# A change to a kernel

A Trainium2 kernel in Tile. Each change is traced through the code before it is run; then its result is given, and at the end why.

## The inputs

From the reference program:

~~~python
D_MODEL = 1024
BATCH = 1
SEQ = 1024
DEPTH = 2
N_EVEN = (DEPTH + 1) // 2
N_ODD = DEPTH // 2
ALPHA = (2.0 * DEPTH) ** 0.25
BETA = (8.0 * DEPTH) ** -0.25
LN_EPS = 1e-5
CONV_DIM = D_MODEL // 2
CONV_WIDTH = 31
SGU_DIM = D_MODEL // 2
SGU_GROUPS = 4
SGU_GROUP_DIM = SGU_DIM // SGU_GROUPS
CHUNK = 128
AB_IN = 2 * CONV_DIM + 2 * SGU_DIM
AB_MIX = CONV_DIM + SGU_DIM
RWKV_HEAD = 64
RWKV_HEADS = D_MODEL // RWKV_HEAD
DECAY_LORA = 64
AAA_LORA = 64
GATE_LORA = 128
GN_EPS = 64e-5
FFN_HIDDEN = -(-8 * D_MODEL // (3 * 256)) * 256
kernel_name = 'hybrid_conv_sgu_rwkv7_deepnorm'
~~~

The reference program's inputs, by name, type and shape:

~~~text
x: float32 [1, 1024, 1024]
ab_w_in: float32 [1, 1024, 2048]
ab_b_in: float32 [1, 2048]
conv_w: float32 [1, 31, 1, 512]
conv_b: float32 [1, 512]
conv_norm_g: float32 [1, 512]
conv_norm_b: float32 [1, 512]
sgu_norm_g: float32 [1, 512]
sgu_norm_b: float32 [1, 512]
sgu_w: float32 [1, 4, 128, 128]
sgu_b: float32 [1, 4, 128]
ab_w_out: float32 [1, 1024, 1024]
ab_b_out: float32 [1, 1024]
rwkv_mu: float32 [1, 6, 1024]
rwkv_w_rkv: float32 [1, 3, 1024, 1024]
rwkv_w0: float32 [1, 1024]
rwkv_w_w1: float32 [1, 1024, 64]
rwkv_w_w2: float32 [1, 64, 1024]
rwkv_a0: float32 [1, 1024]
rwkv_a_w1: float32 [1, 1024, 64]
rwkv_a_w2: float32 [1, 64, 1024]
rwkv_g_w1: float32 [1, 1024, 128]
rwkv_g_w2: float32 [1, 128, 1024]
rwkv_k_k: float32 [1, 1024]
rwkv_k_a: float32 [1, 1024]
rwkv_r_k: float32 [1, 16, 64]
rwkv_ln_g: float32 [1, 1024]
rwkv_ln_b: float32 [1, 1024]
rwkv_w_out: float32 [1, 1024, 1024]
ffn_w_in: float32 [2, 1024, 5632]
ffn_w_out: float32 [2, 2816, 1024]
ln_mix_g: float32 [2, 1024]
ln_mix_b: float32 [2, 1024]
ln_ffn_g: float32 [2, 1024]
ln_ffn_b: float32 [2, 1024]
~~~

## The kernel

This version passes the check below. Parts that the changes do not touch are left out, as marked.

~~~python
from contextlib import ExitStack
import itertools
import math
import concourse.bass as bass
import concourse.tile as tile
from concourse import mybir
from concourse.masks import make_identity
F32 = mybir.dt.float32
F32R = mybir.dt.float32r
F16 = mybir.dt.float16
U8 = mybir.dt.uint8
U32 = mybir.dt.uint32
AF = mybir.ActivationFunctionType
ALU = mybir.AluOpType
PSUM = bass.MemoryType.PSUM
DRAM = bass.MemoryType.DRAM
P = 128
D = 1024
T = 1024
KT = 8
TH = 512
HID = 2816
NHT = HID // P
TAPS = 31
ALPHA = 4.0 ** 0.25
LN_EPS = 1e-5
GN_EPS = 64e-5
CDEC = math.exp(-0.5)
NH = 16
COLS = [("b_in", 12), ("conv_w", TAPS), ("conv_wp", 4 * 32), ("conv_b", 4), ("cn_g", 4), ("cn_b", 4),
        ("mu", 48), ("w0", 8), ("a0", 8), ("k_k", 8), ("k_a", 8), ("r_k", 8),
        ("mix0_g", 8), ("mix0_b", 8), ("ffn0_g", 8), ("ffn0_b", 8), ("mix1_g", 8), ("mix1_b", 8)]
COFF = {}
_o = 0
for _n, _c in COLS:
    COFF[_n] = _o
    _o += _c
NCOLS = _o
ROWS = ["ab_b_out", "mix0_g", "mix0_b", "ffn0_g", "ffn0_b", "mix1_g", "mix1_b", "ffn1_g", "ffn1_b",
        "rln_g", "rln_b"]
HROWS = ["b_v", "sn_g", "sn_b", "sgu_b"]
class Ctx:
    pass
def f(ap):
    return ap.bitcast(F32)
SLOT = 1056
N_ARENA, N_W, N_RAW, N_T = 33, 9, 4, 8
NB_A, NB_B, NB_C = 3, 3, 2
FIRST = 7
LN_A = {3: (0,), 4: (1,), 5: (2,), 6: (3,)}
JP = 4
KEEP = 6
BANKS = "bbbaaacc"
HG = 4
INV = 1
YLATE = 0
ORDER = "CIPCDIPICICCEIPDIEDPPICIPICICIPCI"
SCAN_EARLY = 32
E_EARLY, E_LOAD, E_TURN, E_PER, E_LN = 2, (175, 153, 140, 29), 33, 1, 1
CONV_DVE = (0,)
CONV_PE = (1, 2, 3)
CONV_B = 1
PUMP = dict(dve=5)
TB = 8
def build(tc, xT, xtok, w_ab, w_abv, w_abo, cols, rows, hrows, sguw, f_in, f_out, w_r, w_k, w_v, w_o,
          l_w1, l_a1, l_g1, l_w2, l_a2, l_g2, out, dbg=None):
    nc = tc.nc
    c = Ctx()
    c.tc, c.nc = tc, nc
    c.first_loads = None
    with ExitStack() as es:
        setup(c, es, rows, hrows)
        dram = es.enter_context(tc.tile_pool(name="dram", bufs=1, space=DRAM))
        xres = dram.tile([T, D], F32, name="xres")
        scr = {n: dram.tile([8, P, 8, P], F32, name=f"scr_{n}") for n in ("R", "K", "KN", "KA", "SW")}
        scrv = dram.tile([T, D], F32, name="scr_v")
        scry = dram.tile([T, D], F32, name="scr_y")
        def show(n, tiles):
            if dbg is not None and n in dbg:
                for i, a in enumerate(tiles):
                    nc.sync.dma_start(dbg[n][i * P:(i + 1) * P, :], a)
        res = [dram.tile([T, D], F32, name=f"res{i}") for i in range(2)]
        hscr = dram.tile([NHT, P, T], F32, name="scr_h")
        xc = phase_a(c, xT, xtok, w_ab, w_abv, w_abo, sguw, cols, res[0])
        def masks():
            c.scan = scan_const(c)
        x1 = ffn(c, 0, xc, f_in, f_out, "mix0", "ffn0", res[0], hscr, fp32_out=True, spill=xres, aside=masks)
        if dbg is not None and "b" in dbg:
            nc.sync.dma_start(dbg["b"], xres)
        scan = phase_d(c, scr, scrv, scry, l_g2)
        phase_c(c, x1, scr, scrv, w_r, w_k, w_v, l_w1, l_a1, l_g1, l_w2, l_a2, scan)
        if dbg is not None and "R" in dbg:
            for n in scr:
                nc.sync.dma_start(dbg[n], scr[n])
            nc.sync.dma_start(dbg["V"], scrv)
        xc = phase_e(c, scry, xres, w_o, scan, res[1])
        if dbg is not None and "Y" in dbg:
            nc.sync.dma_start(dbg["Y"], scry)
        ffn(c, 1, xc, f_in, f_out, "mix1", "ffn1", res[1], hscr, final=out)
def setup(c, es, rows, hrows):
    nc, tc = c.nc, c.tc
    const = es.enter_context(tc.tile_pool(name="const", bufs=1))
    c.pool = es.enter_context(tc.tile_pool(name="arena", bufs=1))
    c.psum = es.enter_context(tc.tile_pool(name="psum", bufs=1, space=PSUM))
    c.const = const
    colt = const.tile([P, NCOLS], F32, name="colt")
    c.colt = colt
    c.col = lambda n, i=0: colt[:, COFF[n] + i:COFF[n] + i + 1]
    c.colr = lambda n, i, k: colt[:, COFF[n] + i:COFF[n] + i + k]
    c.row = lambda n: rows[ROWS.index(n):ROWS.index(n) + 1, :]
    c.hrow = lambda n: hrows[HROWS.index(n):HROWS.index(n) + 1, :]
    c.ident = const.tile([P, P], F32, name="ident")
    make_identity(nc, c.ident)
    c.mhalf = const.tile([P, 64], F32, name="mhalf")
    nc.vector.memset(c.mhalf, -0.5)
def big(c, name, dtype=F32, cols=1024):
    t = c.pool.tile([P, SLOT * 4 // mybir.dt.size(dtype)], dtype, name=name, tag="big", bufs=N_ARENA)
    return t[:, 0:cols]
def tmp(c, name, dtype=F32):
    return c.pool.tile([P, 512], dtype, name=name, tag="t", bufs=N_T)
def small(c, shape, name, tag, bufs=4):
    return c.pool.tile(shape, F32, name=name, tag=tag, bufs=bufs)
def bank(c, which, name, shape=None, dtype=F32):
    return c.psum.tile(shape or [P, 512], dtype, name=name, tag="ps" + which,
                       bufs=dict(a=NB_A, b=NB_B, c=NB_C)[which])
def bcast_row(c, row_ap, n, name):
    t = c.pool.tile([P, 1024], F32, name=name, tag="row", bufs=2)
    c.nc.sync.dma_start(t[:, 0:n], row_ap[:, 0:n].to_broadcast([P, n]))
    return t
def raw_load(c, src, n=1024):
    raw = c.pool.tile([P, 1024], F32, name="wraw", tag="wraw", bufs=N_RAW)
    d = c.nc.sync.dma_start(raw[:, 0:n], src)
    if c.first_loads:
        after(c, d, c.first_loads)
    return raw
def load_unit(c, src, arena=False, lo_eng=None):
    nc = c.nc
    raw = raw_load(c, src)
    if arena:
        hi, lo = big(c, "whi", F32R), big(c, "wlo", F32R)
    else:
        hi = c.pool.tile([P, 1024], F32R, name="whi", tag="w", bufs=N_W)
        lo = c.pool.tile([P, 1024], F32R, name="wlo", tag="w", bufs=N_W)
    nc.scalar.copy(hi, raw)
    (lo_eng or nc.vector).tensor_tensor(lo, raw, f(hi), op=ALU.subtract)
    return hi, lo
def split(c, hi, lo, src, on_act=True, eng=None):
    nc = c.nc
    if on_act:
        nc.scalar.copy(hi, src)
    else:
        nc.vector.tensor_copy(hi, src)
    return (eng or nc.vector).tensor_tensor(lo, src, f(hi), op=ALU.subtract)
def pace(c, ins):
    return after(c, ins, c.last_mm)
def after(c, ins, dep):
    c.tc.add_manual_dep(ins.ins, dep.ins.name, mybir.DependencyInfo(
        mybir.DependencyClass.NoSync, mybir.DependencyReason.SCHED_ONLY), reason="pace")
    return ins
def act_half(c, name):
    r = []
    for q in range(4):
        hi = big(c, f"{name}h", F32R).rearrange("p (k t) -> p k t", k=2)
        lo = big(c, f"{name}l", F32R).rearrange("p (k t) -> p k t", k=2)
        r.append((hi, lo))
    return r
def mm3(c, ps, lhs, rhs, start, stop, ls, rs):
    nc = c.nc
    (ah, al), (bh, bl) = lhs, rhs
    nc.tensor.matmul(ps, ls(ah), rs(bh), start=start, stop=False)
    nc.tensor.matmul(ps, ls(ah), rs(bl), start=False, stop=False)
    c.last_mm = nc.tensor.matmul(ps, ls(al), rs(bh), start=False, stop=stop)
def proj_T(c, ps, unit, xs, m=P):
    for k in range(KT):
        mm3(c, ps, unit, xs[k // 2], k == 0, k == KT - 1, lambda w: w[:, k * m:(k + 1) * m],
            lambda a: a[:, k % 2, 0:TH])
def proj_tok(c, ps, units, xs, t, turn=None):
    for k in range(KT):
        mm3(c, ps, xs[k // 2], units[k // 2], k == 0, k == KT - 1, lambda a: a[:, k % 2, t * P:(t + 1) * P],
            lambda w: w[:, (k % 2) * 512:(k % 2) * 512 + 512])
        if turn:
            turn(k)
def norm_stats(c, n):
    return small(c, [P, n // 512, 6], "bst", f"bst{n // 512}")
def norm(c, dst, src, n, st=None, shift=False):
    nc = c.nc
    if st is None:
        st = norm_stats(c, n)
        for i in range(n // 512):
            nc.vector.bn_stats(st[:, i, :], src[:, i * 512:(i + 1) * 512])
    mv = small(c, [P, 2], "bmv", "bmv")
    nc.vector.bn_aggr(mv, st)
# ... lines 193 to 195 left out
    c.last_pow = nc.gpsimd.tensor_tensor(r, ve, c.mhalf[:, 0:1], op=ALU.pow)
    if dst is None and not shift:
        return mv[:, 0:1], r
    nb = small(c, [P, 1], "nb", "nb")
    nc.vector.scalar_tensor_tensor(nb, mv[:, 0:1], -1.0, r, op0=ALU.mult, op1=ALU.mult)
    if dst is None:
        return nb, r
    nc.scalar.activation(dst, src, AF.Identity, bias=nb, scale=r)
def ln_to_T(c, acc, tt, gname, dest, norms, fp32_out=False, st=None):
    nc = c.nc
    norm(c, acc, acc, D, st)
    nc.sync.dma_start(norms[tt * P:(tt + 1) * P, :], acc)
    h, col = tt // 4, (tt % 4) * P
    if not fp32_out:
        xt = dest.x[tt] = big(c, "xt").rearrange("p (k t) -> p k t", k=KT)
    for q in range(2):
        pt = bank(c, "b", "pt", [P, 4, P])
        for j in range(4):
            nc.tensor.transpose(pt[:, j, :], acc[:, (q * 4 + j) * P:(q * 4 + j + 1) * P], c.ident)
        for j in range(4):
            k = q * 4 + j
            d = dest[h][k // 2][:, k % 2, 1 + col:1 + col + P] if fp32_out else xt[:, k, :]
            if j % 2 == 0:
                nc.vector.tensor_scalar(d, pt[:, j, :], c.col(gname + "_g", k), c.col(gname + "_b", k),
                                        op0=ALU.mult, op1=ALU.add)
            else:
                nc.scalar.activation(d, pt[:, j, :], AF.Identity, bias=c.col(gname + "_b", k),
                                     scale=c.col(gname + "_g", k))
        if not fp32_out and h == 0:
            dest.put(c, ("11", "21")[q], tt, xt[:, q * 4:q * 4 + 4, :])
class Seven:
    def __init__(self):
        self.x, self.B = [None] * 8, {}
    def put(self, c, name, t, src):
        if name not in self.B:
            self.B[name] = [tuple(big(c, "xc" + e, F32R).rearrange("p (k t) -> p k t", k=2) for e in "hl")
                            for _ in range(2)]
        s = slice(t % 4 * P, t % 4 * P + P)
        for e, (hi, lo) in enumerate(self.B[name]):
            split(c, hi[:, :, s], lo[:, :, s], src[:, 2 * e:2 * e + 2, :])
    def combine(self, c):
        sub = lambda d, a, b: c.nc.vector.tensor_tensor(d, a, b, op=ALU.subtract)
        x11, x21 = [x[:, 0:4, :] for x in self.x[0:4]], [x[:, 4:8, :] for x in self.x[0:4]]
        x12, x22 = [x[:, 0:4, :] for x in self.x[4:8]], [x[:, 4:8, :] for x in self.x[4:8]]
        for t in range(4):
            t2 = tmp(c, "t2").rearrange("p (k t) -> p k t", k=4)
            sub(x11[t], x12[t], x11[t])
            sub(t2, x22[t], x11[t])
            self.put(c, "t2", t, t2)
            sub(x21[t], x21[t], t2)
        for t in range(4):
            self.put(c, "t1", t, x11[t])
        for t in range(4):
            sub(x12[t], x22[t], x12[t])
            self.put(c, "t3", t, x12[t])
        for name, x in (("t4", x21), ("22", x22)):
            for t in range(4):
                self.put(c, name, t, x[t])
def ln_gain(c, x, rows):
    c.nc.gpsimd.tensor_tensor(x, x, rows[0], op=ALU.mult)
    c.nc.gpsimd.tensor_tensor(x, x, rows[1], op=ALU.add)
def ln_rows(c, name):
    return bcast_row(c, c.row(name + "_g"), D, "g_row"), bcast_row(c, c.row(name + "_b"), D, "b_row")
def phase_a(c, xT, xtok, w_ab, w_abv, w_abo, sguw, cols, res):
    nc = c.nc
    xs, loads = [], []
    def load_x(h, qs=range(4)):
        if len(xs) <= h:
            xs.append(act_half(c, "x"))
        for q in qs:
            raw = big(c, "xraw")
            loads.append(nc.sync.dma_start(raw, xT[h, :, q * 1024:(q + 1) * 1024]))
            if len(loads) > 1:
                after(c, loads[-1], loads[-2])
            split(c, xs[h][q][0], xs[h][q][1], raw.rearrange("p (k t) -> p k t", k=2))
    yin = [None] * 4
    consts = {}
    def load_consts():
        ca, cb, cc = big(c, "ca"), big(c, "cb"), big(c, "cc")
        for d, n in ((ca[:, 0:512], "b_v"), (ca[:, 512:], "sn_g"), (cb[:, 0:512], "sn_b"), (cb[:, 512:], "sgu_b")):
            nc.sync.dma_start(d, c.hrow(n).to_broadcast([P, 512]))
            consts[n] = d
        wsT = cc[:, 0:512].rearrange("p (g t) -> p g t", g=4)
        nc.sync.dma_start(wsT, sguw)
        nc.gpsimd.affine_select(wsT, wsT, pattern=[[0, 4], [1, P]], compare_op=ALU.is_ge, fill=0.0, base=0,
                                channel_multiplier=-1)
        consts["wsT"] = wsT
    acc = [None] * 8
    queue, co = {}, []
    def pump(n=None):
        for k, g in list(queue.items()):
            for _ in range(n or PUMP[k]):
                if next(g, "end") == "end":
                    del queue[k]
                    break
    ready = set()
    done = {(j, h): False for j in range(4) for h in range(2)}
    def drain(h):
        while not all(done[j, h] for j in range(4)):
            pump(1)
    def in_proj():
        for j in range(4):
            if j == 0:
# ... lines 299 to 304 left out
                c.first_loads = loads[FIRST]
            else:
                wv, wg = load_unit(c, w_ab[j]), load_unit(c, w_ab[4 + j])
            for h in range(2):
# ... lines 309 to 312 left out
                proj_T(c, pg, wg, xs[h])
                sg = tmp(c, "sg")
                nc.scalar.activation(sg, pg, AF.Sigmoid, bias=c.col("b_in", 4 + j))
                if j == h == 0:
                    co.extend([[big(c, "co").rearrange("p (k t) -> p k t", k=2) for _ in range(2)] for _ in range(2)])
                    queue.update(dve=conv_dve())
                    nc.vector.tensor_tensor(same, c.ident[:, 0:32], c.ident[:, 32:64], op=ALU.add)
                    nc.vector.tensor_tensor(same, same, c.ident[:, 64:96], op=ALU.add)
                    nc.vector.tensor_tensor(same, same, c.ident[:, 96:128], op=ALU.add)
                if h == 0:
                    yin[j] = big(c, "yin", cols=30 + T + 2)
                    nc.vector.memset(yin[j][:, 0:30], 0.0)
                    nc.vector.memset(yin[j][:, 30 + T:], 0.0)
                nc.vector.scalar_tensor_tensor(yin[j][:, 30 + h * TH:30 + (h + 1) * TH], pv, c.col("b_in", j), sg,
                                               op0=ALU.add, op1=ALU.mult)
                ready.add((j, h))
                pump()
            if j in CONV_PE:
                shifted(j)
            if j - 1 in CONV_PE:
                conv_pe(j - 1)
    same = c.const.tile([P, 32], F32, name="same")
    Y, Wd = {}, {}
    def shifted(j):
        Y[j] = [big(c, "ysh", cols=1052) for _ in range(4)]
        for g in range(4):
            for s_ in range(4):
                nc.sync.dma_start(Y[j][g][32 * s_:32 * s_ + 32, :], yin[j][32 * g:32 * g + 32, s_:s_ + 1052])
        w = small(c, [P, 32], "wtap", "wtap", 2)
        nc.vector.tensor_copy(w, c.colr("conv_wp", j * 32, 32))
        nc.vector.memset(w[96:128, 28:32], 0.0)
        Wd[j] = c.pool.tile([P, 1024], F32, name="wdiag", tag="row", bufs=2)
        nc.vector.tensor_tensor(Wd[j].rearrange("p (b c) -> p b c", c=32), w.unsqueeze(2).to_broadcast([P, 32, 32]),
                                same.unsqueeze(1).to_broadcast([P, 32, 32]), op=ALU.mult)
    def conv_pe(j):
        for h in range(2):
            p = bank(c, "c", "pcv")
            for b in range(TB):
                for g in range(4):
                    c.last_mm = nc.tensor.matmul(
                        p[32 * g:32 * g + 32, :], Wd[j][:, b * P + 32 * g:b * P + 32 * g + 32],
                        Y[j][g][:, h * TH + 4 * b:h * TH + 4 * b + TH], start=b == 0, stop=b == TB - 1,
                        skip_group_check=True)
            nc.scalar.activation(co[h][j // 2][:, j % 2, :], p, AF.Identity, bias=c.col("conv_b", j))
            done[j, h] = True
    def u_proj(j):
        wu = first_u if j == 0 else load_unit(c, w_ab[8 + j])
        for h in range(2):
            pu = bank(c, "a", "pu")
            proj_T(c, pu, wu, xs[h])
            if j == h == 0:
                v_mix(7, v)
            g = tmp(c, "ug")
            nc.scalar.activation(g, pu, AF.Gelu_apprx_tanh, bias=c.col("b_in", 8 + j))
            z = u[h][j // 2][:, j % 2, :]
            nc.vector.tensor_tensor(z, z, g, op=ALU.mult)
            pump()
        if j % 2 == 1:
            for h in range(2):
                split(c, yz[h][2 + j // 2][0], yz[h][2 + j // 2][1], u[h][j // 2])
    def v_proj(tt, units, v):
        p = bank(c, "a", "pvv")
        proj_tok(c, p, units, xs[tt // 4], tt % 4)
        v[tt] = tmp(c, "v")
        nc.vector.tensor_tensor(v[tt], p, consts["b_v"], op=ALU.add)
        nc.scalar.activation(v[tt], v[tt], AF.Gelu_apprx_tanh)
        mean, r = norm(c, None, v[tt], 512)
        nc.vector.scalar_tensor_tensor(v[tt], v[tt], mean, consts["sn_g"], op0=ALU.subtract, op1=ALU.mult)
        nc.vector.scalar_tensor_tensor(v[tt], v[tt], r, consts["sn_b"], op0=ALU.mult, op1=ALU.add)
    def v_mix(tt, v):
        h, t = tt // 4, tt % 4
        p = bank(c, "c", "psv", [P, 4, P])
        for g in range(4):
            nc.tensor.matmul(p[:, g, :], v[tt][:, g * P:(g + 1) * P], consts["wsT"][:, g, :], start=True, stop=True)
        for e in range(2):
            nc.vector.tensor_tensor(u[h][e][:, :, t * P:(t + 1) * P], p[:, 2 * e:2 * e + 2, :],
                                    consts["sgu_b"].rearrange("p (g t) -> p g t", g=4)[:, 2 * e:2 * e + 2, :],
                                    op=ALU.add)
    def taps(j, h):
        return (co[h][j // 2][:, j % 2, :], lambda i: yin[j][:, h * TH + i:h * TH + i + TH],
                lambda i: c.col("conv_w", j * TAPS + i), c.col("conv_b", j))
    def conv_dve():
        for j, h in itertools.product(CONV_DVE, range(2)):
            while (j, h) not in ready:
                yield
            o, src, w, b = taps(j, h)
            pace(c, nc.vector.tensor_scalar(o, src(0), w(0), b, op0=ALU.mult, op1=ALU.add))
            for i in range(1, TAPS):
                yield
                pace(c, nc.vector.scalar_tensor_tensor(o, src(i), w(i), o, op0=ALU.mult, op1=ALU.add))
            done[j, h] = True
            yield
    def conv_norm(tt):
        h, t = tt // 4, tt % 4
        pt = bank(c, "b", "ct", [P, 4, P])
        for j in range(4):
            nc.tensor.transpose(pt[:, j, :], co[h][j // 2][:, j % 2, t * P:(t + 1) * P], c.ident)
        nb, r = norm(c, None, pt.rearrange("p j t -> p (j t)"), 512, shift=True)
        for e in range(2):
            nc.scalar.activation(co[h][e][:, :, t * P:(t + 1) * P], pt[:, 2 * e:2 * e + 2, :], AF.Identity, bias=nb,
                                 scale=r)
    def conv_act(tt):
        h, t = tt // 4, tt % 4
        p2 = bank(c, "b", "ct2", [P, 4, P])
        for j in range(4):
            nc.tensor.transpose(p2[:, j, :], co[h][j // 2][:, j % 2, t * P:(t + 1) * P], c.ident)
        ys = tmp(c, "ys").rearrange("p (j t) -> p j t", j=4)
        for j in range(4):
            nc.scalar.activation(ys[:, j, :], p2[:, j, :], AF.Silu, bias=c.col("cn_b", j), scale=c.col("cn_g", j))
        for e in range(2):
            hi, lo = yz[h][e]
            split(c, hi[:, :, t * P:(t + 1) * P], lo[:, :, t * P:(t + 1) * P], ys[:, 2 * e:2 * e + 2, :])
    xc = Seven()
    def ln(tt):
        ln_to_T(c, acc[tt], tt, "mix0", xc, res)
# ... lines 428 to 432 left out
    for tt in range(8):
# ... lines 434 to 470 left out
    for tt in range(8):
# ... lines 472 to 482 left out
    for tt in range(4, 8):
        ln(tt)
    return xc
def ffn(c, layer, xc, f_in, f_out, before, lnname, res, hscr, fp32_out=False, final=None, spill=None, aside=None):
    nc = c.nc
    def block(src):
        t_ = c.pool.tile([P, 1024], F32R, name="wb", tag="w", bufs=N_W)
        hi, lo = t_[:, 0:512], t_[:, 512:1024]
        split(c, hi, lo, src)
        return hi, lo
    def prod(ps, w, name, start=False):
        for k in range(4):
            (ah, al), (bh, bl) = w, xc.B[name][k // 2]
            for i, (a_, b_) in enumerate(((ah, bh), (ah, bl), (al, bh))):
                c.last_mm = nc.tensor.matmul(ps, a_[:, k * P:(k + 1) * P], b_[:, k % 2, :],
                                             start=start and k == i == 0, stop=False, skip_group_check=True)
    done = {}
    def first(j, raw):
        keep_ = big(c, "p1")
        p1, sg = keep_[:, 0:512], keep_[:, 512:1024]
        px = bank(c, "a", "px")
        prod(px, block(raw[:, 0:512]), "11", True)
        nc.scalar.copy(p1, px)
        yield
        prod(px, block(raw[:, 512:1024]), "21")
        nc.scalar.activation(sg, px, AF.Silu)
        done[j] = p1, sg
        yield
    def hidden(j):
        raw, rup = raw_load(c, f_in[layer, 2 * j]), raw_load(c, f_in[layer, 2 * j + 1])
        half = None
        if j not in done:
            half = first(j, raw)
            next(half)
        a11, a12, a21, a22 = raw[:, 0:512], raw[:, 512:1024], rup[:, 0:512], rup[:, 512:1024]
        sums = [c.pool.tile([P, 1024], F32, name="sums", tag="row", bufs=2) for _ in range(2)]
        s1, s3, s2, s4 = [t_[:, e * 512:(e + 1) * 512] for t_ in sums for e in range(2)]
        nc.vector.tensor_tensor(s1, a21, a22, op=ALU.add)
        nc.vector.tensor_tensor(s2, s1, a11, op=ALU.subtract)
        nc.vector.tensor_tensor(s3, a11, a21, op=ALU.subtract)
        nc.vector.tensor_tensor(s4, a12, s2, op=ALU.subtract)
        py, pz = bank(c, "b", "py"), bank(c, "c", "pz")
        prod(py, block(s2), "t2", True)
        if half is None:
            p1 = done[j][0]
            u2 = tmp(c, "u2")
            nc.vector.tensor_tensor(u2, py, p1, op=ALU.add)
            prod(pz, block(s1), "t1", True)
            prod(py, block(s3), "t3")
        u3 = tmp(c, "u3")
        if half is not None:
            prod(pz, block(s1), "t1", True)
            next(half)
            p1 = done[j][0]
            u2 = tmp(c, "u2")
            nc.vector.tensor_tensor(u2, py, p1, op=ALU.add)
            prod(py, block(s3), "t3")
        p1, sg = done.pop(j)
        hf = big(c, "hf")
        nc.vector.tensor_tensor(u3, py, p1, op=ALU.add)
        nc.vector.tensor_tensor(u3, pz, u3, op=ALU.add)
        prod(py, block(a22), "t4")
        up = tmp(c, "up")
        nc.vector.tensor_tensor(up, py, p1, op=ALU.add)
        nc.vector.tensor_tensor(hf[:, 0:512], up, sg, op=ALU.mult)
        prod(pz, block(s4), "22")
        nc.vector.tensor_tensor(u2, pz, u2, op=ALU.add)
        nc.scalar.activation(u2, u2, AF.Silu)
        nc.vector.tensor_tensor(hf[:, 512:1024], u3, u2, op=ALU.mult)
        nc.sync.dma_start(hscr[j], hf)
    acc, dest, kept = [None] * 8, [], {}
    def load_hidden(i):
        raw = raw_load(c, hscr[i])
        hi, lo = big(c, "hh", F32R), big(c, "hl", F32R)
        split(c, hi, lo, raw)
        return hi, lo
    def down(n):
# ... lines 560 to 562 left out
        def mm(tt, i, hs, w):
            if i == 0:
                ps[tt] = bank(c, BANKS[tt], "pd")
            mm3(c, ps[tt], hs, w, i == 0, i == NHT - 1, lambda y: y[:, tt * P:(tt + 1) * P], lambda w_: w_)
            if i == NHT - 1:
                if n == 0:
                    st[tt] = norm_stats(c, D)
                nc.vector.scalar_tensor_tensor(acc[tt][:, s], acc[tt][:, s], ALPHA, ps[tt], op0=ALU.mult, op1=ALU.add)
                nc.vector.bn_stats(st[tt][:, n, :], acc[tt][:, s])
        def load(i):
            hs = kept[i] if i in kept else load_hidden(i)
            if n == 0 and i in tail:
                kept[i] = hs
            return hs, block(raw_load(c, f_out[layer, i][:, s], 512)[:, 0:512])
# ... lines 577 to 585 left out
        if n:
            ops = [load(i) for i in tail]
            for tt in range(8):
                for i, (hs, w) in zip(tail, ops):
                    mm(tt, i, hs, w)
                if final is not None:
                    ln_out(tt)
                elif tt > 1:
# ... lines 594 to 598 left out
    def ln_out(tt):
        a, rows_ = acc[tt], slice(tt * P, (tt + 1) * P)
        mean, r = norm(c, None, a, D, st[tt])
        if tt < 7:
            nb = small(c, [P, 1], "nb", "nb")
            nc.vector.scalar_tensor_tensor(nb, mean, -1.0, r, op0=ALU.mult, op1=ALU.mult)
        for n in range(2):
            s = slice(n * 512, (n + 1) * 512)
            if n == 0 and tt < 7:
                nc.scalar.activation(a[:, s], a[:, s], AF.Identity, bias=nb, scale=r)
                nc.gpsimd.tensor_tensor(a[:, s], a[:, s], g_row[:, s], op=ALU.mult)
                nc.gpsimd.tensor_tensor(a[:, s], a[:, s], b_row[:, s], op=ALU.add)
            else:
                nc.vector.scalar_tensor_tensor(a[:, s], a[:, s], mean, g_row[:, s], op0=ALU.subtract, op1=ALU.mult)
                nc.vector.scalar_tensor_tensor(a[:, s], a[:, s], r, b_row[:, s], op0=ALU.mult, op1=ALU.add)
            (nc.sync if n else nc.scalar).dma_start(final[rows_, s], a[:, s])
    def ln(tt):
        a = acc[tt]
        if tt % 4 == 0:
            if fp32_out:
                dest.append([big(c, "x1", cols=1056).rearrange("p (k t) -> p k t", k=2) for _ in range(4)])
                for q in range(4):
                    first = dest[-1][q][:, :, 0:1]
                    if tt == 0:
                        nc.vector.memset(first, 0.0)
                    else:
                        nc.vector.tensor_copy(first, dest[0][q][:, :, TH:TH + 1])
            else:
                dest.append(act_half(c, "xf"))
        ln_to_T(c, a, tt, lnname, dest, spill, fp32_out=fp32_out, st=st[tt])
    for j in range(JP):
        for _ in first(j, raw_load(c, f_in[layer, 2 * j])):
            pass
        if j == 0:
            xc.combine(c)
    for j in range(NHT):
        hidden(j)
        if j == 1 and aside:
            aside()
    rows_ = ln_rows(c, before)
    down(0)
    if final is not None:
        g_row, b_row = ln_rows(c, lnname)
    down(1)
    return dest
def phase_c(c, x1, scr, scrv, w_r, w_k, w_v, l_w1, l_a1, l_g1, l_w2, l_a2, scan):
    nc = c.nc
    sel2 = c.scan.sel2
    ghid = c.ghid = [big(c, f"ghid{i}", F32R) for i in range(2)]
    def spill(n, k, h, src):
        dst = scr[n][4 * h:4 * h + 4, :, k, :].rearrange("c p t -> p c t")
        nc.sync.dma_start(dst, src.rearrange("p (c t) -> p c t", c=4))
    c.omu = c.const.tile([P, 48], F32, name="omu")
    nc.vector.tensor_scalar(c.omu, c.colr("mu", 0, 48), -1.0, 1.0, op0=ALU.mult, op1=ALU.add)
    jobs = []
    def add(gen, steps):
        jobs.append([gen, steps])
    def step(left=1):
        n = -(-sum(j[1] for j in jobs) // (left + 1))
        for _ in range(n):
            if next(jobs[0][0], "end") == "end":
                assert jobs[0][1] == 1
            jobs[0][1] -= 1
            if not jobs[0][1]:
                jobs.pop(0)
    def flush():
        while jobs:
            step(0)
    def mix(h, i, r):
        for k in range(KT):
            if k % 2 == 0:
                r.append((big(c, "xih", F32R).rearrange("p (k t) -> p k t", k=2),
                          big(c, "xil", F32R).rearrange("p (k t) -> p k t", k=2)))
            x = x1[h][k // 2][:, k % 2, :]
            t_ = tmp(c, "xit")
            nc.scalar.activation(t_, x[:, 0:TH], AF.Copy, scale=c.col("mu", i * 8 + k))
            hi, lo = r[k // 2]
            nc.vector.scalar_tensor_tensor(t_, x[:, 1:1 + TH], c.omu[:, i * 8 + k:i * 8 + k + 1], t_, op0=ALU.mult,
# ... lines 677 to 680 left out
    def heavy(h, i):
        r = []
        add(mix(h, i, r), KT)
        return r
    def light(h, i, src, m, func, out):
        pair = m == 64
        def steps():
            r = []
            if pair:
                u = c.pool.tile([P, 1024], F32R, name="whl", tag="w", bufs=N_W).rearrange("p (k e m) -> p k e m", k=KT, e=2)
# ... lines 691 to 695 left out
            def mm(k):
                if pair:
                    nc.tensor.matmul(p, u[:, k].rearrange("p e m -> p (e m)"), r[k // 2][0][:, k % 2, 0:TH],
                                     start=k == 0, stop=k == KT - 1, skip_group_check=True)
                    nc.tensor.matmul(p[0:m, :], u[:, k, 0, :], r[k // 2][1][:, k % 2, 0:TH],
                                     start=False, stop=k == KT - 1, skip_group_check=True)
                else:
                    mm3(c, p[0:m, :], u, r[k // 2], k == 0, k == KT - 1, lambda w: w[:, k * m:(k + 1) * m],
                        lambda a: a[:, k % 2, 0:TH])
# ... lines 705 to 723 left out
    def unit2(src):
        raw = raw_load(c, src)
        u = c.pool.tile([P, 1024], F32R, name="whl", tag="w", bufs=N_W)
        nc.scalar.copy(u, raw)
        nc.vector.tensor_tensor(u[64:], raw[64:], f(u[64:]), op=ALU.subtract)
        return u
    def lora2(u, hid, k):
        p = bank(c, "c", "pl")
        s = slice(k * P, (k + 1) * P)
        nc.tensor.matmul(p, u[:, s], hid[0], start=True, stop=False)
        c.last_mm = nc.tensor.matmul(p, u[0:64, s], hid[1], start=False, stop=True)
        return p
    def low_rank(h):
        hid = []
        for n in range(2):
            t_ = c.pool.tile([P, 1024], F32R, name="hid", tag="row", bufs=2)
            hid.append((t_[:, 0:512], t_[0:64, 512:1024]))
        light(h, 1, l_w1, 64, AF.Tanh, hid[0])
        add(w_steps(h, hid[0]), KT)
        light(h, 4, l_a1, 64, None, hid[1])
        return hid[1]
    def w_steps(h, hw):
        uw = unit2(l_w2)
        for k in range(KT):
            p = lora2(uw, hw, k)
            sw = sp()
            nc.scalar.activation(sw, p, AF.Sigmoid, bias=c.col("w0", k))
            spill("SW", k, h, sw)
            if k < KT - 1:
                yield
    def gate(h):
        light(h, 5, l_g1, P, AF.Sigmoid, [g[:, h * TH:(h + 1) * TH] for g in ghid])
# ... lines 756 to 805 left out
    def do_r(h, xi, rest=None):
        for k in range(KT):
            p = bank(c, "a", "pr")
            proj_T(c, p, load_unit(c, w_r[k]), xi)
            r = sp()
            nc.scalar.copy(r, p)
            spill("R", k, h, r)
            if rest and k == 0:
                rest()
            step(KT - 1 - k)
    def do_v(h, xi, rest=None, turn=None):
        for n in range(2):
            units = [load_unit(c, w_v[n, q]) for q in range(4)]
            for t in range(4):
# ... lines 820 to 824 left out
                nc.sync.dma_start(scrv[tt * P:(tt + 1) * P, n * 512:(n + 1) * 512], v)
                if rest and n == t == 0:
                    rest()
                step(7 - n * 4 - t)
# ... lines 829 to 845 left out
    turns = itertools.islice(scan, SCAN_EARLY)
    do_v(1, xv, turn=lambda k: k % 2 and next(turns, None))
def level_view(ap, m, second):
    v = ap.rearrange("p h (b e m) -> p h b e m", e=2, m=m)
    return v[:, :, :, 1 if second else 0, :]
def scan_const(c):
    nc, const = c.nc, c.const
    s = Ctx()
    PR = HG // 2
    s.sel2 = const.tile([P, 2], F32, name="sel2")
    nc.gpsimd.memset(s.sel2, 1.0)
    nc.gpsimd.affine_select(s.sel2, s.sel2, pattern=[[-64, 2]], compare_op=ALU.is_ge, fill=0.0, base=0,
                            channel_multiplier=1)
    nc.gpsimd.affine_select(s.sel2, s.sel2, pattern=[[64, 2]], compare_op=ALU.is_ge, fill=0.0, base=63,
                            channel_multiplier=-1)
    s.ident16 = const.tile([P, P], F16, name="ident16")
    nc.vector.tensor_copy(s.ident16, c.ident)
    s.rst = const.tile([P, PR, P], F32, name="rst")
    nc.vector.memset(s.rst, 1.0)
    nc.vector.memset(s.rst[:, :, 0:1], 0.0)
    s.mA = const.tile([P, 4, P], U8, name="mA")
    mtmp = lambda n: c.pool.tile([P, 1024], F32, name="mtmp", tag="row", bufs=2)[:, 0:n]
    ta = mtmp(512).rearrange("p (a t) -> p a t", a=4)
    nc.gpsimd.memset(ta, 1.0)
    for i in range(4):
        nc.gpsimd.affine_select(ta[:, i, :], ta[:, i, :], pattern=[[1, P]], compare_op=ALU.is_ge, fill=0.0,
                                base=-(i % 2), channel_multiplier=-1)
    nc.gpsimd.tensor_copy(s.mA, ta)
    s.mT, s.mTT = {}, {}
    m = 1
    while m < P:
        nb = P // (2 * m)
        for which in (0, 1):
            t_ = mtmp(P)
            nc.gpsimd.memset(t_, 1.0)
            v = t_.rearrange("p (b e m) -> p b e m", e=2, m=m)
            lo_, hi_ = (-m, 2 * m - 1) if which == 0 else (0, m - 1)
            nc.gpsimd.affine_select(v, v, pattern=[[-2 * m, nb], [0, 2], [0, m]], compare_op=ALU.is_ge,
                                    fill=0.0, base=lo_, channel_multiplier=1)
            nc.gpsimd.affine_select(v, v, pattern=[[2 * m, nb], [0, 2], [0, m]], compare_op=ALU.is_ge,
                                    fill=0.0, base=hi_, channel_multiplier=-1)
            nc.gpsimd.memset(v[:, :, 1 - which, :], 0.0)
            d = const.tile([P, HG, 64], U8, name=f"mk{m}_{which}")
            nc.gpsimd.tensor_copy(d.rearrange("p h (b m) -> p h b m", m=m),
                                  v[:, :, which, :].unsqueeze(1).to_broadcast([P, HG, nb, m]))
            (s.mTT if which else s.mT)[m] = d
        m *= 2
    s.rkb = const.tile([P, 8, 2], F32, name="rkb")
    nc.vector.memset(s.rkb, 0.0)
    nc.vector.tensor_copy(s.rkb[0:64, :, 0], c.colr("r_k", 0, 8)[0:64, :])
    nc.vector.tensor_copy(s.rkb[64:128, :, 1], c.colr("r_k", 0, 8)[64:128, :])
    return s
class Ring:
    def __init__(self, c, name, n, count, dtype=F32):
        self.bufs, self.i = [], 0
        per = SLOT * 4 // mybir.dt.size(dtype) // n
        while len(self.bufs) < count:
            t = big(c, name, dtype, cols=per * n)
            for k in range(min(per, count - len(self.bufs))):
                self.bufs.append(t[:, k * n:(k + 1) * n])
    def __call__(self):
        r = self.bufs[self.i % len(self.bufs)]
        self.i += 1
        return r
def phase_d(c, scr, scrv, scry, l_g2):
    nc, tc, sc = c.nc, c.tc, c.scan
    NG = NH // HG
    PR = HG // 2
    W = PR * P
    NA = INV + 2
    A4 = lambda a: a.rearrange("p (a t) -> p a t", a=4)
    A2 = lambda a: a.rearrange("p (a t) -> p a t", a=PR)
    AH = lambda a: a.rearrange("p (h t) -> p h t", h=HG)
    flat = lambda a: a.rearrange("p a b -> p (a b)")
    ghid, R1 = c.ghid, {}
    def rings(plan, n, dtype=F32):
        pool, at = Ring(c, plan[0][0], n, sum(k for _, k in plan), dtype).bufs, 0
        for name, k in plan:
            r = Ring.__new__(Ring)
            r.bufs, r.i = pool[at:at + k], 0
            at += k
            R1[name] = r
# ... lines 928 to 938 left out
    at = [big(c, "AT") for _ in range(NA * HG // 2)]
    AT = [[A4(at[(b * HG + h) // 2][:, (h % 2) * 512:(h % 2) * 512 + 512]) for h in range(HG)] for b in range(NA)]
    for i, t_ in enumerate(at):
# ... lines 942 to 948 left out
    S = [None] * NG
    fresh = [True]
    def keep(ins):
        if fresh[0]:
            pace(c, ins)
        fresh[0] = False
        c.last_mm = ins
    def mm(*a, **k):
        keep(nc.tensor.matmul(*a, **k))
    def tr(*a):
        keep(nc.tensor.transpose(*a))
# ... lines 960 to 1032 left out
        for nm, src in (("ktm", u.kt), ("btm", u.bt)):
# ... lines 1034 to 1052 left out
    def inverse(u):
        L, Tm, Tt = u.L, u.Tm, u.Tt
        v4 = lambda a, m: a.rearrange("p h (b m) -> p h b m", m=m)
        for m in (2, 4, 8, 16, 32, 64):
            G = AH(R1["G"]())
# ... lines 1058 to 1077 left out
    def chain(u, nxt):
        g, ch = u.g, u.ch
        A, S0 = u.AT, S[g]
# ... lines 1081 to 1083 left out
        def add(name, p, l, r):
            mm(p, l, r, start=name not in begun, stop=False, skip_group_check=True)
            begun.add(name)
        def tri(name, p, a, x):
            for e in range(2):
                r = slice(e * 64, e * 64 + 64)
                mm(p[r], a[:, r], x, start=(name, e) not in begun and name not in begun, stop=False,
                   skip_group_check=True)
                begun.add((name, e))
        def outer(name, p, a, x):
            for h in range(HG):
                e, k = h % 2, h // 2
                r = slice(e * 64, e * 64 + 64)
                mm(p[r, k, :], a[:, k, r], hs(x, h), start=(name, e) not in begun, stop=False, skip_group_check=True)
                begun.add((name, e))
# ... lines 1099 to 1123 left out
        U = R1["U"]()
        nc.scalar.copy(U, p1)
        yield
        py = bank(c, "a", "py")[:, 0:W]
# ... lines 1128 to 1178 left out
    def through(gen):
        for _ in gen:
            pass
# ... lines 1182 to 1186 left out
    def store(u):
        nc.sync.dma_start(scry[u.ch * P:(u.ch + 1) * P, u.g * W:(u.g + 1) * W], u.y)
# ... lines 1189 to 1217 left out
def phase_e(c, scry, xres, w_o, scan, res):
    nc = c.nc
    acc, xc, ys, st = [None] * 8, Seven(), [None] * 8, [None] * 8
    def last_unit():
        raw, r = raw_load(c, w_o[0, 3]), ([], [])
        for e in range(2):
            src = raw[:, e * 512:(e + 1) * 512]
            for lst, nm in zip(r, ("hi", "lo")):
                lst.append(tmp(c, "wq" + nm, F32R))
            split(c, r[0][e], r[1][e], src)
        return r
# ... lines 1229 to 1244 left out
    def mmh(tt, n, b):
        p = bank(c, b, "po")
        for k in range(KT):
            mm3(c, p, ys[tt], units[n][k // 2], k == 0, k == KT - 1, lambda y_: y_[:, k, :],
                lambda w: w[k % 2] if isinstance(w, list) else w[:, (k % 2) * 512:(k % 2) * 512 + 512])
            yield
        an = acc[tt][:, n * 512:(n + 1) * 512]
        nc.vector.scalar_tensor_tensor(an, an, ALPHA, p, op0=ALU.mult, op1=ALU.add)
        nc.vector.bn_stats(st[tt][:, n, :], an)
    def ln(tt):
        ln_to_T(c, acc[tt], tt, "mix1", xc, res, st=st[tt])
    def early():
        for tt in range(E_EARLY):
            if tt == 0:
                yield from get_y(tt, "c")
            if tt + 1 < E_EARLY:
                yield from get_y(tt + 1, "c")
            yield from mmh(tt, 0, "c")
    def through(gen):
        for _ in gen:
            pass
    total = 32 * sum(ORDER.count(s) for s in "CIP") - SCAN_EARLY
    rows_ = [big(c, "g_row"), c.pool.tile([P, 1024], F32, name="b_row", tag="w", bufs=N_W)]
# ... lines 1268 to 1284 left out
    for h in range(2):
        for tt in range(4 * h, 4 * h + 4):
# ... lines 1287 to 1293 left out
        for tt in range(4 * h, 4 * h + 4):
# ... lines 1295 to 1297 left out
        for tt in range(4 * h + 4 - E_LN, 4 * h + 4):
            ln(tt)
    return xc
def layout(i):
    import numpy as np
    A = lambda n: np.ascontiguousarray(np.asarray(i[n]))
    x = A("x")[0]
    o = {}
    o["xT"] = np.ascontiguousarray(x.reshape(2, TH, KT, P).transpose(0, 3, 2, 1)).reshape(2, P, KT * TH)
    o["xtok"] = x
    def stat(w, n):
        return np.ascontiguousarray(w.reshape(KT, P, n, P).transpose(2, 1, 0, 3)).reshape(n, P, KT * P)
    def mov(w):
        return np.ascontiguousarray(w.reshape(4, 2, P, 512).transpose(0, 2, 1, 3)).reshape(4, P, 1024)
    w = A("ab_w_in")[0]
    o["w_ab"] = stat(w[:, :1536], 12)
    o["w_abv"] = mov(w[:, 1536:])
    o["w_abo"] = A("ab_w_out")[0].reshape(KT, P, D)
    colv = lambda v: v.reshape(-1, P).T
    def taps_by_four(w):
        w = np.concatenate([w, w[-1:]]).reshape(TB, 4, 4, 4, 32)
        return w.transpose(1, 4, 2, 0, 3).reshape(P, 4 * TB * 4)
    b = A("ab_b_in")[0]
    vec = {"b_in": colv(b[:1536]),
           "conv_w": A("conv_w")[0, :, 0, :P].T,
           "conv_wp": taps_by_four(A("conv_w")[0, :, 0, :]), "conv_b": colv(A("conv_b")[0]), "cn_g": colv(A("conv_norm_g")[0]), "cn_b": colv(A("conv_norm_b")[0]),
           "mu": A("rwkv_mu")[0].reshape(6 * 8, P).T, "w0": colv(A("rwkv_w0")[0]), "a0": colv(A("rwkv_a0")[0]),
           "k_k": colv(A("rwkv_k_k")[0]), "k_a": colv(A("rwkv_k_a")[0]), "r_k": colv(A("rwkv_r_k")[0].reshape(-1))}
    for l in range(2):
        vec[f"mix{l}_g"], vec[f"mix{l}_b"] = colv(A("ln_mix_g")[l]), colv(A("ln_mix_b")[l])
        vec[f"ffn{l}_g"], vec[f"ffn{l}_b"] = colv(A("ln_ffn_g")[l]), colv(A("ln_ffn_b")[l])
    o["cols"] = np.ascontiguousarray(np.concatenate([vec[n] for n, _ in COLS], axis=1))
    rv = {"ab_b_out": A("ab_b_out")[0], "rln_g": A("rwkv_ln_g")[0], "rln_b": A("rwkv_ln_b")[0]}
    for l in range(2):
        rv[f"mix{l}_g"], rv[f"mix{l}_b"] = A("ln_mix_g")[l], A("ln_mix_b")[l]
        rv[f"ffn{l}_g"], rv[f"ffn{l}_b"] = A("ln_ffn_g")[l], A("ln_ffn_b")[l]
    o["rows"] = np.ascontiguousarray(np.stack([rv[n] for n in ROWS]))
    o["hrows"] = np.ascontiguousarray(np.stack([b[1536:], A("sgu_norm_g")[0], A("sgu_norm_b")[0],
                                                A("sgu_b")[0].reshape(-1)]))
    o["sguw"] = np.ascontiguousarray(A("sgu_w")[0].transpose(2, 0, 1))
    fi = A("ffn_w_in").reshape(2, KT, P, 2, NHT, P).transpose(0, 4, 3, 2, 1, 5)
    o["f_in"] = np.ascontiguousarray(fi).reshape(2, 2 * NHT, P, KT * P)
    o["f_out"] = A("ffn_w_out").reshape(2, NHT, P, D)
    wr = A("rwkv_w_rkv")[0]
    o["w_r"], o["w_k"] = stat(wr[0], 8), stat(wr[1], 8)
    o["w_v"] = np.stack([mov(wr[2][:, :512]), mov(wr[2][:, 512:])])
    wo = A("rwkv_w_out")[0]
    o["w_o"] = np.stack([mov(wo[:, :512]), mov(wo[:, 512:])])
    def l1(w):
        m = w.shape[1]
        t_ = w.reshape(KT, P, m).transpose(1, 0, 2).reshape(P, KT * m)
        return np.ascontiguousarray(np.concatenate([t_] * (1024 // (KT * m)), axis=1))
    o["l_w1"], o["l_a1"], o["l_g1"] = l1(A("rwkv_w_w1")[0]), l1(A("rwkv_a_w1")[0]), l1(A("rwkv_g_w1")[0])
    dup = lambda w: np.ascontiguousarray(np.concatenate([w, w], axis=0))
    o["l_w2"], o["l_a2"] = dup(A("rwkv_w_w2")[0]), dup(A("rwkv_a_w2")[0])
    o["l_g2"] = A("rwkv_g_w2")[0]
    return o
def kernel(**inputs):
# ... lines 1356 to 1360 left out
    for n, a in layout(inputs).items():
        arrays[f"in_{n}_dram"] = a
        args[n] = nc.dram_tensor(f"in_{n}_dram", a.shape, mybir.dt.from_np(a.dtype), kind="ExternalInput").ap()
    args["out"] = nc.dram_tensor("out_0_dram", (T, D), F32, kind="ExternalOutput").ap()
# ... lines 1365 to 1369 left out
~~~

## The check

Each version is built for the chip and then run in the instruction-level simulator with its race detector on. The run must end, and the outputs must be finite and agree with the reference within bounds. A version can fail by a data race, a semaphore race, a deadlock, NaN or inf, wrong values, a read of memory that it has not written, or a refusal by the build. The simulator fills memory that was never written with NaN and refuses most reads of bytes that still belong to an earlier tile. Tile gives a tile its slot at its first write; tiles of one tag take their slots in the order in which the code first writes them, while other ready work may be reordered; a deadlock over slots is found when the kernel is built.

## Change 1, to the kernel above

~~~diff
--- before.py
+++ after.py
@@ -27,7 +27,7 @@
 GN_EPS = 64e-5
 CDEC = math.exp(-0.5)
 NH = 16
-COLS = [("b_in", 12), ("conv_w", TAPS), ("conv_wp", 4 * 32), ("conv_b", 4), ("cn_g", 4), ("cn_b", 4),
+COLS = [("b_in", 12), ("conv_w", 2 * TAPS), ("conv_wp", 2 * 32), ("conv_b", 4), ("cn_g", 4), ("cn_b", 4),
         ("mu", 48), ("w0", 8), ("a0", 8), ("k_k", 8), ("k_a", 8), ("r_k", 8),
         ("mix0_g", 8), ("mix0_b", 8), ("ffn0_g", 8), ("ffn0_b", 8), ("mix1_g", 8), ("mix1_b", 8)]
 COFF = {}
@@ -44,7 +44,7 @@
 def f(ap):
     return ap.bitcast(F32)
 SLOT = 1056
-N_ARENA, N_W, N_RAW, N_T = 33, 9, 4, 8
+N_ARENA, N_W, N_RAW, N_T = 34, 9, 3, 8
 NB_A, NB_B, NB_C = 3, 3, 2
 FIRST = 7
 LN_A = {3: (0,), 4: (1,), 5: (2,), 6: (3,)}
@@ -57,8 +57,8 @@
 ORDER = "CIPCDIPICICCEIPDIEDPPICIPICICIPCI"
 SCAN_EARLY = 32
 E_EARLY, E_LOAD, E_TURN, E_PER, E_LN = 2, (175, 153, 140, 29), 33, 1, 1
-CONV_DVE = (0,)
-CONV_PE = (1, 2, 3)
+CONV_DVE = (0, 1)
+CONV_PE = (2, 3)
 CONV_B = 1
 PUMP = dict(dve=5)
 TB = 8
@@ -207,50 +207,52 @@
     nc.sync.dma_start(norms[tt * P:(tt + 1) * P, :], acc)
     h, col = tt // 4, (tt % 4) * P
     if not fp32_out:
-        xt = dest.x[tt] = big(c, "xt").rearrange("p (k t) -> p k t", k=KT)
+        if tt % 2 == 0:
+            for q in range(2):
+                dest.x[q][tt // 2] = big(c, "xt").rearrange("p (u k t) -> p u k t", u=2, k=4)
     for q in range(2):
         pt = bank(c, "b", "pt", [P, 4, P])
         for j in range(4):
             nc.tensor.transpose(pt[:, j, :], acc[:, (q * 4 + j) * P:(q * 4 + j + 1) * P], c.ident)
         for j in range(4):
             k = q * 4 + j
-            d = dest[h][k // 2][:, k % 2, 1 + col:1 + col + P] if fp32_out else xt[:, k, :]
+            d = dest[h][k // 2][:, k % 2, 1 + col:1 + col + P] if fp32_out else dest.x[q][tt // 2][:, tt % 2, j, :]
             if j % 2 == 0:
                 nc.vector.tensor_scalar(d, pt[:, j, :], c.col(gname + "_g", k), c.col(gname + "_b", k),
                                         op0=ALU.mult, op1=ALU.add)
             else:
                 nc.scalar.activation(d, pt[:, j, :], AF.Identity, bias=c.col(gname + "_b", k),
                                      scale=c.col(gname + "_g", k))
-        if not fp32_out and h == 0:
-            dest.put(c, ("11", "21")[q], tt, xt[:, q * 4:q * 4 + 4, :])
+        if not fp32_out and h == 0 and tt % 2:
+            dest.put(c, ("11", "21")[q], tt // 2, dest.x[q][tt // 2])
 class Seven:
     def __init__(self):
-        self.x, self.B = [None] * 8, {}
-    def put(self, c, name, t, src):
+        self.x, self.B = [[None] * 4, [None] * 4], {}
+    def put(self, c, name, u, src):
         if name not in self.B:
             self.B[name] = [tuple(big(c, "xc" + e, F32R).rearrange("p (k t) -> p k t", k=2) for e in "hl")
                             for _ in range(2)]
-        s = slice(t % 4 * P, t % 4 * P + P)
+        s = slice(u % 2 * 256, u % 2 * 256 + 256)
         for e, (hi, lo) in enumerate(self.B[name]):
-            split(c, hi[:, :, s], lo[:, :, s], src[:, 2 * e:2 * e + 2, :])
+            v = lambda a: a[:, :, s].rearrange("p k (u t) -> p u k t", u=2)
+            split(c, v(hi), v(lo), src[:, :, 2 * e:2 * e + 2, :])
     def combine(self, c):
         sub = lambda d, a, b: c.nc.vector.tensor_tensor(d, a, b, op=ALU.subtract)
-        x11, x21 = [x[:, 0:4, :] for x in self.x[0:4]], [x[:, 4:8, :] for x in self.x[0:4]]
-        x12, x22 = [x[:, 0:4, :] for x in self.x[4:8]], [x[:, 4:8, :] for x in self.x[4:8]]
-        for t in range(4):
-            t2 = tmp(c, "t2").rearrange("p (k t) -> p k t", k=4)
-            sub(x11[t], x12[t], x11[t])
-            sub(t2, x22[t], x11[t])
-            self.put(c, "t2", t, t2)
-            sub(x21[t], x21[t], t2)
-        for t in range(4):
-            self.put(c, "t1", t, x11[t])
-        for t in range(4):
-            sub(x12[t], x22[t], x12[t])
-            self.put(c, "t3", t, x12[t])
+        (x11, x12), (x21, x22) = [(x[0:2], x[2:4]) for x in self.x]
+        for u in range(2):
+            t2 = big(c, "t2").rearrange("p (u k t) -> p u k t", u=2, k=4)
+            sub(x11[u], x12[u], x11[u])
+            sub(t2, x22[u], x11[u])
+            self.put(c, "t2", u, t2)
+            sub(x21[u], x21[u], t2)
+        for u in range(2):
+            self.put(c, "t1", u, x11[u])
+        for u in range(2):
+            sub(x12[u], x22[u], x12[u])
+            self.put(c, "t3", u, x12[u])
         for name, x in (("t4", x21), ("22", x22)):
-            for t in range(4):
-                self.put(c, name, t, x[t])
+            for u in range(2):
+                self.put(c, name, u, x[u])
 def ln_gain(c, x, rows):
     c.nc.gpsimd.tensor_tensor(x, x, rows[0], op=ALU.mult)
     c.nc.gpsimd.tensor_tensor(x, x, rows[1], op=ALU.add)
@@ -339,7 +341,7 @@
             for s_ in range(4):
                 nc.sync.dma_start(Y[j][g][32 * s_:32 * s_ + 32, :], yin[j][32 * g:32 * g + 32, s_:s_ + 1052])
         w = small(c, [P, 32], "wtap", "wtap", 2)
-        nc.vector.tensor_copy(w, c.colr("conv_wp", j * 32, 32))
+        nc.vector.tensor_copy(w, c.colr("conv_wp", (j - 2) * 32, 32))
         nc.vector.memset(w[96:128, 28:32], 0.0)
         Wd[j] = c.pool.tile([P, 1024], F32, name="wdiag", tag="row", bufs=2)
         nc.vector.tensor_tensor(Wd[j].rearrange("p (b c) -> p b c", c=32), w.unsqueeze(2).to_broadcast([P, 32, 32]),
@@ -629,8 +631,7 @@
     for j in range(JP):
         for _ in first(j, raw_load(c, f_in[layer, 2 * j])):
             pass
-        if j == 0:
-            xc.combine(c)
+    xc.combine(c)
     for j in range(NHT):
         hidden(j)
         if j == 1 and aside:
@@ -864,8 +865,8 @@
     nc.vector.memset(s.rst, 1.0)
     nc.vector.memset(s.rst[:, :, 0:1], 0.0)
     s.mA = const.tile([P, 4, P], U8, name="mA")
-    mtmp = lambda n: c.pool.tile([P, 1024], F32, name="mtmp", tag="row", bufs=2)[:, 0:n]
-    ta = mtmp(512).rearrange("p (a t) -> p a t", a=4)
+    mtmp = tmp(c, "mtmp")
+    ta = mtmp.rearrange("p (a t) -> p a t", a=4)
     nc.gpsimd.memset(ta, 1.0)
     for i in range(4):
         nc.gpsimd.affine_select(ta[:, i, :], ta[:, i, :], pattern=[[1, P]], compare_op=ALU.is_ge, fill=0.0,
@@ -876,7 +877,7 @@
     while m < P:
         nb = P // (2 * m)
         for which in (0, 1):
-            t_ = mtmp(P)
+            t_ = mtmp[:, 0:P]
             nc.gpsimd.memset(t_, 1.0)
             v = t_.rearrange("p (b e m) -> p b e m", e=2, m=m)
             lo_, hi_ = (-m, 2 * m - 1) if which == 0 else (0, m - 1)
@@ -1315,12 +1316,12 @@
     o["w_abo"] = A("ab_w_out")[0].reshape(KT, P, D)
     colv = lambda v: v.reshape(-1, P).T
     def taps_by_four(w):
-        w = np.concatenate([w, w[-1:]]).reshape(TB, 4, 4, 4, 32)
-        return w.transpose(1, 4, 2, 0, 3).reshape(P, 4 * TB * 4)
+        w = np.concatenate([w, w[-1:]]).reshape(TB, 4, 2, 4, 32)
+        return w.transpose(1, 4, 2, 0, 3).reshape(P, 2 * TB * 4)
     b = A("ab_b_in")[0]
     vec = {"b_in": colv(b[:1536]),
-           "conv_w": A("conv_w")[0, :, 0, :P].T,
-           "conv_wp": taps_by_four(A("conv_w")[0, :, 0, :]), "conv_b": colv(A("conv_b")[0]), "cn_g": colv(A("conv_norm_g")[0]), "cn_b": colv(A("conv_norm_b")[0]),
+           "conv_w": A("conv_w")[0, :, 0, :2 * P].reshape(TAPS, 2, P).transpose(2, 1, 0).reshape(P, 2 * TAPS),
+           "conv_wp": taps_by_four(A("conv_w")[0, :, 0, 2 * P:]), "conv_b": colv(A("conv_b")[0]), "cn_g": colv(A("conv_norm_g")[0]), "cn_b": colv(A("conv_norm_b")[0]),
            "mu": A("rwkv_mu")[0].reshape(6 * 8, P).T, "w0": colv(A("rwkv_w0")[0]), "a0": colv(A("rwkv_a0")[0]),
            "k_k": colv(A("rwkv_k_k")[0]), "k_a": colv(A("rwkv_k_a")[0]), "r_k": colv(A("rwkv_r_k")[0].reshape(-1))}
     for l in range(2):
~~~

### Trace

1. Hunks in order.
   - `COLS`: `conv_w` goes from 31 to 62 columns and `conv_wp` from 128 to 64.
   - Pools: tag "big" goes from 33 to 34 slots, "wraw" from 4 to 3.
   - Convolution: block 1 moves from TensorE to VectorE.
   - `ln_to_T`/`Seven`: the `xt` tiles are regrouped as [half q][token pair], and `put` works on 256 tokens.
   - `combine`: two trips instead of four, with `t2` now in "big".
   - `shifted`: the `conv_wp` index is now `(j - 2) * 32`.
   - `ffn`: `combine` moves after the four `first` calls.
   - `scan_const`: one `mtmp` in tag "t" replaces the "row" tiles.
   - `layout`: the tap arrays are repacked.

2. Space, in bytes per partition. "big" adds 1056*4 = 4224 and "wraw" drops 4096, a net of +128. `NCOLS` was 12+31+128+8+48+40+48 = 315, or 1260 B; it is now 282, or 1128 B. With padding to 32 B that is 1280 against 1152, a change of -128. The sum is zero, so the total that fitted still fits.

3. Are the tap columns right? `taps` reads column `j * TAPS + i`. The host takes (31,256), reshapes to (31,2,128), transposes to (128,2,31) and flattens to 62, so column j*31+i holds tap i of channel 128j+p. The last read is j=1, i=30, column 61, inside 62.

4. `conv_wp`: (32,256) has 8192 elements and 8*4*2*4*32 = 8192. After the transpose, row = s*32+c and column = jj*32 + b*4 + g. `shifted(2)` reads columns 0..31 and `shifted(3)` reads 32..63. `conv_pe` uses `b * P + 32 * g`, which is block b*4+g. The memset of `w[96:128, 28:32]` clears s=3, b=7, the nonexistent tap 31. This agrees.

5. Is every block convolved? `conv_dve` walks (0,0),(0,1),(1,0),(1,1), each with 31 taps, and sets `done`. `ready` gates each one, so block 1 is not read before `yin[1]` is written. `conv_pe(2)` runs at the end of j=3. The call for block 3 is in left-out lines; block 3 was a TensorE block before and remains one. `drain` pumps until all `done` flags are set, and the generator now supplies those of (1,h). `co[h][0]` has both halves written by VectorE and `co[h][1]` both from `conv_pe`.

6. Does holding `yin[1]` longer exhaust "big"? Before, its last readers were the `shifted(1)` DMAs; now it is the last tap of (1,1). That is one more slot held, while the four `ysh` tiles of block 1 vanish. `yin[0]` is still released after the same 64 pumped steps. The extra demand is at most one tile and there is one extra slot. The full phase total depends on left-out lines of `in_proj` and the loops after it.

7. `ln_to_T`: at tt=0 two tiles are made, at tt=2 two more, up to tt=6, making eight. Before there was one per tt. Use is one higher after even tt and equal after odd tt. The eight `xc` tiles of "11" and "21" now appear at tt=1, not tt=0. An excess of one is again met by slot 34. Could this coincide with `yin[1]`? The norms follow the output projection, which needs the convolved half; for half 1 the exact order is left out.

8. Indices: the tile of 1024 is (u 2, k 4, t 128), and `dest.x[q][tt // 2][:, tt % 2, j, :]` is [P,128]. tt=7 gives index 3, the last of four. `put` runs at tt=1 with u=0 and at tt=3 with u=1; both halves are written by then, given ascending tt. The printed `LN_A` and `range(4, 8)` are ascending.

9. `put`: `s` is 0:256 or 256:512. `a[:, :, s]` becomes [P, u2, k2, 128], with strides u 128, k 512. The source `src[:, :, 2 * e:2 * e + 2, :]` is [P,2,2,128] with strides u 512, k 128. The shapes match, and the token column is 256u+128(tt%2) = 128*tt. Is the extra dimension legal? There are three free dimensions. The Trainium skill's page on DVE scalar operands gives the two-tensor form three 3-D patterns, and the SBUF page names a 4-D operand layout; partitions still come from dim 0. `f` bitcasts between equal-size dtypes, so the shape holds.

10. `combine` values: `self.x[0]` gives x11 (pairs 0,1) and x12 (pairs 2,3), and `self.x[1]` gives x21 and x22, the same quarters as before. Each trip forms x11 = x12-x11, t2 = x22-x11, x21 = x21-t2, and later x12 = x22-x12. x12 is overwritten only after its use in x11, and "11"/"21" were copied by `put` earlier. The algebra is unchanged.

11. Slots in `combine`, now with four `p1` tiles alive.
    - Start: x 8 + B 8 + p1 4 = 20.
    - First trip: t2 makes 21, its B tiles 25. The second t2 makes 26, and both go, leaving 24.
    - "t1": 28, then x11 leaves, 26.
    - "t3": 30, then x12 leaves, 28.
    - "t4": 32, then x21 leaves, 30.
    - "22": 34, then x22 leaves, 32.
    
    The peak of 34 equals the slots. Each release waited on depends only on earlier splits and subtractions, so no cycle forms. `hidden(0)` then adds `hf`, giving 33.

12. Do the four `first` calls need anything from `combine`? They use "11" and "21" only, both filled by tt=3. `done` holds four `p1` tiles, as before.

13. "wraw" at 3: `hidden` holds `raw` and `rup`, two at once, and every `load_unit`, `block` and `load_hidden` consumes one right away. `last_unit` holds one. No printed line holds four. The left-out parts of `get_y` and `out_proj` are not visible.

14. `mtmp`: one 512-column tile, with `ta` using all of it and the masks `[:, 0:P]`. Each trip starts with `memset(t_, 1.0)`, after the copy into `d`; Tile orders that write after the read. It is the only "t" tile of `scan_const`, and `hidden` needs `u2`, `u3` and `up` besides, well within 8. Its users do not depend on later "t" tiles.

15. Weighing: indices, shapes and algebra close, and space balances to the byte. The riskiest new access is the first write of the "22" tiles at exactly 34 slots, closed by `N_ARENA = 34` with the x21 releases before it. The remaining risk is a slot deadlock in left-out phase code. The forecast is that the version passes.

Verdict before the run: it passes the check (chance of passing: 84 in 100).

### Result

The version passed the check. It also gave the right result on a Trainium2 chip.

## Why change 1 passed

A near version deadlocked:

~~~text
DeadlockException: Deadlock detected!
Tile xcl_2854 (needed by I-2858, InstTensorTensor from kernel.py::153) is waiting for a slot of tag 'big' of pool 'arena' (bufs=33); all of that tag's slots are held by p1_2651, p1_2687, p1_2723, p1_2759, xch_2250, xch_2252, xch_2267, xch_2269, xch_2796, xch_2798, xch_2813, xch_2815, xch_2826, xch_2828, xch_2839, xch_2841, xch_2851, xch_2853, xcl_2251, xcl_2253, xcl_2268, xcl_2270, xcl_2797, xcl_2799, xcl_2814, xcl_2816, xcl_2827, xcl_2829, xcl_2840, xcl_2842, xcl_2852, xt_2535, xt_2599.
[cut]
~~~

From that version to this one:

~~~diff
--- before.py
+++ after.py
@@ -45,5 +45,5 @@
     return ap.bitcast(F32)
 SLOT = 1056
-N_ARENA, N_W, N_RAW, N_T = 33, 9, 4, 8
+N_ARENA, N_W, N_RAW, N_T = 34, 9, 3, 8
 NB_A, NB_B, NB_C = 3, 3, 2
 FIRST = 7
~~~

The tightest place is `combine`, which now runs after all four `first` calls, while four `p1` tiles are held. At the last first write of `put(c, "22", 0, ...)`, 28 split tiles (seven names, four each), four `p1` and the two x22 tiles are alive: 34. The line that holds them is `N_ARENA, N_W, N_RAW, N_T = 34, 9, 3, 8`.

The near version has 33 slots. Its message lists 4 `p1`, 14 `xch`, 13 `xcl` and 2 `xt`, which is 33, and the tile that waits is `xcl_2854`. This is likely the second `lo` tile of "22", first written by the subtract in `split` in `put(c, "22", 0, ...)`. The two `xt` holders are likely x22. That subtract reads the first of them, and the second is still to be read by the next `put`. So neither can be released before the waiting write: the last subtract of that next `put` writes the same waiting tile.

The rule comes from the check's description and the message: a tile takes its slot at its first write, and a wait for a slot is a deadlock, found by the build, when every slot's release needs the waiting write itself or work that cannot run before it. The extra slot costs 4224 bytes per partition and the dropped "wraw" slot returns 4096. The smaller `colt` of this version returns the other 128.

The trace in hindsight. The forecast was right. Step 11 decided it: its peak of 34 is what the message confirms, 33 held and one waiting.

Step 2 is false in "315, or 1260 B" and "it is now 282, or 1128 B". The three convolution vectors take 12 columns, so the counts are 319 (1276 B) and 286 (1144 B). Padded to 32 B they are still 1280 and 1152, so the balance stands.

Step 6 is false in "the same 64 pumped steps": two halves of 31 taps give 62.

Steps 5, 6, 7 and 13 leaned partly on left-out lines of the convolution, norm order and loads; the pass settles those doubts for slots. Step 9's operand shapes were accepted by the build, and the chip run gave the right result.

To carry over. When a consumer that allocates many tiles is moved behind calls that keep tiles alive, count the live tiles of the tag at each first write up to the last one, including the source tile that the write itself still reads, and compare the peak with `bufs`.
